# Expert down projection in 64-row output blocks, and a shorter final norm with the result stored in column halves from two queues

A Trainium2 kernel in raw Bass, reviewed for correctness before it was run.

## The reference

~~~python
import math
import jax, jax.numpy as jnp
from jax import lax
import numpy as np
D_MODEL = 1024
BATCH = 1
SEQ = 256
DEPTH = 2
CHUNK = 64
N_MIXERS = 3
ROPE_THETA = 500000.0
EPS = 1e-6
NEG = -1e30
SWA_HEADS = 16
SWA_KV_HEADS = 2
SWA_HEAD_DIM = 64
SWA_WINDOW = 128
SWA_WINDOW_CHUNKS = SWA_WINDOW // CHUNK
SWA_ROT_DIM = SWA_HEAD_DIM // 4
SWA_QKV_DIM = (SWA_HEADS + 2 * SWA_KV_HEADS) * SWA_HEAD_DIM
SSM_D_INNER = 2 * D_MODEL
SSM_HEAD_DIM = 64
SSM_HEADS = SSM_D_INNER // SSM_HEAD_DIM
SSM_GROUPS = 8
SSM_STATE = 128
SSM_CONV = 4
SSM_BLOCK = CHUNK
SSM_CONV_DIM = SSM_D_INNER + 2 * SSM_GROUPS * SSM_STATE
SSM_IN_DIM = SSM_D_INNER + SSM_CONV_DIM + SSM_HEADS
MLA_HEADS = 16
MLA_Q_RANK = 768
MLA_KV_RANK = 256
MLA_NOPE_DIM = 64
MLA_ROPE_DIM = 32
MLA_V_DIM = 64
MLA_Q_BLOCK = 128
MLA_DOWN_DIM = MLA_Q_RANK + MLA_KV_RANK + MLA_ROPE_DIM
D_FF = 3584
N_EXPERTS = 8
TOP_K = 2
kernel_name = 'hybrid_swa_ssd_mla_moe_trunk'
def rmsnorm(x, g):
    xf = x.astype(jnp.float32)
    y = xf * lax.rsqrt(jnp.mean(xf * xf, axis=-1, keepdims=True) + EPS)
    return (y * g.astype(jnp.float32)).astype(x.dtype)
def rope_tables(positions, rot_dim):
    inv_freq = ROPE_THETA ** (-jnp.arange(0, rot_dim, 2, dtype=jnp.float32) / rot_dim)
    ang = positions.astype(jnp.float32)[..., None] * inv_freq
    return jnp.cos(ang), jnp.sin(ang)
def _apply_rope(t, cos, sin):
    tf = t.astype(jnp.float32)
    t1, t2 = jnp.split(tf, 2, axis=-1)
    c = cos[:, :, None, :]
    s = sin[:, :, None, :]
    return jnp.concatenate([t1 * c - t2 * s, t2 * c + t1 * s], axis=-1).astype(t.dtype)
def _partial_rope(t, cos, sin):
    return jnp.concatenate([_apply_rope(t[..., :SWA_ROT_DIM], cos, sin), t[..., SWA_ROT_DIM:]], axis=-1)
def _band_chunks(t, n_back):
    n_chunks = t.shape[1]
    tp = jnp.pad(t, [(0, 0), (n_back, 0)] + [(0, 0)] * (t.ndim - 2))
    return jnp.concatenate([tp[:, j:j + n_chunks] for j in range(n_back + 1)], axis=2)
def swa_sink_attention(h, cos, sin, w_qkv, b_qkv, sinks, w_o):
    bsz, seq, _ = h.shape
    n_chunks = seq // CHUNK
    grp = SWA_HEADS // SWA_KV_HEADS
    n_back = SWA_WINDOW_CHUNKS - 1
    qkv = h @ w_qkv + b_qkv
    q, k, v = jnp.split(qkv, [SWA_HEADS * SWA_HEAD_DIM, (SWA_HEADS + SWA_KV_HEADS) * SWA_HEAD_DIM], axis=-1)
    q = _partial_rope(q.reshape(bsz, seq, SWA_HEADS, SWA_HEAD_DIM), cos, sin)
    k = _partial_rope(k.reshape(bsz, seq, SWA_KV_HEADS, SWA_HEAD_DIM), cos, sin)
    q = q.reshape(bsz, n_chunks, CHUNK, SWA_KV_HEADS, grp, SWA_HEAD_DIM)
    k = _band_chunks(k.reshape(bsz, n_chunks, CHUNK, SWA_KV_HEADS, SWA_HEAD_DIM), n_back)
    v = _band_chunks(v.reshape(bsz, n_chunks, CHUNK, SWA_KV_HEADS, SWA_HEAD_DIM), n_back)
    s = jnp.einsum('bcqkgd,bcskd->bckgqs', q, k, preferred_element_type=jnp.float32) * (SWA_HEAD_DIM ** -0.5)
    key_chunk = jnp.arange(n_chunks)[:, None] - n_back + jnp.arange(n_back + 1)[None, :]
    valid = jnp.repeat(key_chunk >= 0, CHUNK, axis=1)
    s = jnp.where(valid[None, :, None, None, None, :], s, NEG)
    sink = sinks.astype(jnp.float32).reshape(1, 1, SWA_KV_HEADS, grp, 1, 1)
    m = jnp.maximum(jnp.max(s, axis=-1, keepdims=True), sink)
    p = jnp.exp(s - m)
    p = p / (jnp.sum(p, axis=-1, keepdims=True) + jnp.exp(sink - m))
    o = jnp.einsum('bckgqs,bcskd->bcqkgd', p.astype(v.dtype), v)
    return o.reshape(bsz, seq, SWA_HEADS * SWA_HEAD_DIM) @ w_o
def _causal_dwconv(u, w, b):
    y = lax.conv_general_dilated(u, w[:, None, :].astype(u.dtype), window_strides=(1,), padding=[(SSM_CONV - 1, 0)], dimension_numbers=('NWC', 'WIO', 'NWC'), feature_group_count=u.shape[-1])
    return y + b
def _ssd_scan(x, dt, a, bm, cm):
    bsz, seq, grp, rep, hp = x.shape
    n_chunks = seq // SSM_BLOCK
    blk = SSM_BLOCK
    def to_chunks(t):
        return jnp.moveaxis(t.reshape(bsz, n_chunks, blk, *t.shape[2:]), 1, 0)
    causal = jnp.tril(jnp.ones((blk, blk), dtype=bool))
    def step(state, inp):
        xk, dtk, bk, ck = inp
        xf = xk.astype(jnp.float32)
        bf = bk.astype(jnp.float32)
        cf = ck.astype(jnp.float32)
        acum = jnp.cumsum(dtk * a, axis=1)
        seg = acum[:, :, None] - acum[:, None, :]
        decay = jnp.exp(jnp.where(causal[None, :, :, None, None], seg, -jnp.inf))
        cb = jnp.einsum('btgn,bsgn->btsg', cf, bf)
        xdt = xf * dtk[..., None]
        y_diag = jnp.einsum('btsgr,bsgrp->btgrp', cb[..., None] * decay, xdt)
        y_off = jnp.einsum('btgn,bgrpn->btgrp', cf, state) * jnp.exp(acum)[..., None]
        last = acum[:, -1]
        w_s = jnp.exp(last[:, None] - acum)
        new_state = state * jnp.exp(last)[..., None, None] + jnp.einsum('bsgn,bsgr,bsgrp->bgrpn', bf, w_s, xdt)
        return new_state, (y_diag + y_off).astype(xk.dtype)
    state0 = jnp.zeros((bsz, grp, rep, hp, bm.shape[-1]), jnp.float32)
    _, y = lax.scan(step, state0, (to_chunks(x), to_chunks(dt), to_chunks(bm), to_chunks(cm)))
    return jnp.moveaxis(y, 0, 1).reshape(x.shape)
def mamba2_ssd(h, w_in, conv_w, conv_b, dt_bias, a_log, d_skip, norm_g, w_out):
    bsz, seq, _ = h.shape
    rep = SSM_HEADS // SSM_GROUPS
    zxbcdt = h @ w_in
    z, xbc, dt = jnp.split(zxbcdt, [SSM_D_INNER, SSM_D_INNER + SSM_CONV_DIM], axis=-1)
    xbc = jax.nn.silu(_causal_dwconv(xbc, conv_w, conv_b))
    xs, bm, cm = jnp.split(xbc, [SSM_D_INNER, SSM_D_INNER + SSM_GROUPS * SSM_STATE], axis=-1)
    xs = xs.reshape(bsz, seq, SSM_GROUPS, rep, SSM_HEAD_DIM)
    bm = bm.reshape(bsz, seq, SSM_GROUPS, SSM_STATE)
    cm = cm.reshape(bsz, seq, SSM_GROUPS, SSM_STATE)
    dt = jax.nn.softplus(dt.astype(jnp.float32) + dt_bias.astype(jnp.float32)).reshape(bsz, seq, SSM_GROUPS, rep)
    a = -jnp.exp(a_log.astype(jnp.float32)).reshape(SSM_GROUPS, rep)
    y = _ssd_scan(xs, dt, a, bm, cm)
    y = y + xs * d_skip.reshape(SSM_GROUPS, rep)[..., None].astype(xs.dtype)
    y = y.reshape(bsz, seq, SSM_D_INNER)
    y = rmsnorm(y * jax.nn.silu(z), norm_g)
    return y @ w_out
def mla_attention(h, cos, sin, w_down, q_norm, kv_norm, w_uq, w_ukv, w_o):
    bsz, seq, _ = h.shape
    lat = h @ w_down
    c_q, c_kv, k_rope = jnp.split(lat, [MLA_Q_RANK, MLA_Q_RANK + MLA_KV_RANK], axis=-1)
    q = (rmsnorm(c_q, q_norm) @ w_uq).reshape(bsz, seq, MLA_HEADS, MLA_NOPE_DIM + MLA_ROPE_DIM)
    q_nope, q_rope = jnp.split(q, [MLA_NOPE_DIM], axis=-1)
    q_rope = _apply_rope(q_rope, cos, sin)
    kv = (rmsnorm(c_kv, kv_norm) @ w_ukv).reshape(bsz, seq, MLA_HEADS, MLA_NOPE_DIM + MLA_V_DIM)
    k_nope, v = jnp.split(kv, [MLA_NOPE_DIM], axis=-1)
    k_rope = _apply_rope(k_rope[:, :, None, :], cos, sin)[:, :, 0, :]
    scale = (MLA_NOPE_DIM + MLA_ROPE_DIM) ** -0.5
    n_blocks = seq // MLA_Q_BLOCK
    key_chunk = jnp.arange(seq) // CHUNK
    def to_blocks(t):
        return jnp.moveaxis(t.reshape(bsz, n_blocks, MLA_Q_BLOCK, *t.shape[2:]), 1, 0)
    def attend(args):
        qn, qr, idx = args
        q_chunk = (idx * MLA_Q_BLOCK + jnp.arange(MLA_Q_BLOCK)) // CHUNK
        s = (jnp.einsum('bqhd,bkhd->bhqk', qn, k_nope, preferred_element_type=jnp.float32) + jnp.einsum('bqhr,bkr->bhqk', qr, k_rope, preferred_element_type=jnp.float32)) * scale
        s = jnp.where(key_chunk[None, :] <= q_chunk[:, None], s, NEG)
        p = jax.nn.softmax(s, axis=-1)
        return jnp.einsum('bhqk,bkhd->bqhd', p.astype(v.dtype), v)
    o = lax.map(attend, (to_blocks(q_nope), to_blocks(q_rope), jnp.arange(n_blocks)))
    o = jnp.moveaxis(o, 0, 1).reshape(bsz, seq, MLA_HEADS * MLA_V_DIM)
    return o @ w_o
def swiglu(h, w_gu, w_down):
    g, u = jnp.split(h @ w_gu, 2, axis=-1)
    return (jax.nn.silu(g) * u) @ w_down
def moe_swiglu(h, w_router, w_gu, w_down):
    logits = (h @ w_router).astype(jnp.float32)
    top_v, top_i = lax.top_k(logits, TOP_K)
    gates = jax.nn.softmax(top_v, axis=-1)
    combine = jnp.sum(jax.nn.one_hot(top_i, N_EXPERTS, dtype=jnp.float32) * gates[..., None], axis=-2)
    combine = combine.astype(h.dtype)
    out = jnp.zeros_like(h)
    for e in range(N_EXPERTS):
        out = out + combine[..., e:e + 1] * swiglu(h, w_gu[e], w_down[e])
    return out
def setup_inputs(seed: int = 0) -> dict:
    key = jax.random.key(seed)
    ks = iter(jax.random.split(key, 48))
    def nrm(shape, fan_in):
        return jax.random.normal(next(ks), shape, jnp.float32) * (fan_in ** -0.5)
    def gain(shape):
        return 1.0 + 0.02 * jax.random.normal(next(ks), shape, jnp.float32)
    def small(shape, scale):
        return scale * jax.random.normal(next(ks), shape, jnp.float32)
    n_a = len(range(0, DEPTH, N_MIXERS))
    n_b = len(range(1, DEPTH, N_MIXERS))
    n_c = len(range(2, DEPTH, N_MIXERS))
    n_dense = len(range(0, DEPTH, 2))
    n_moe = len(range(1, DEPTH, 2))
    x = jax.random.normal(next(ks), (BATCH, SEQ, D_MODEL), jnp.float32)
    offset = jax.random.randint(next(ks), (BATCH, 1), 0, 1 << 16, dtype=jnp.int32)
    positions = offset + jnp.arange(SEQ, dtype=jnp.int32)[None, :]
    dt0 = jnp.exp(jax.random.uniform(next(ks), (n_b, SSM_HEADS), jnp.float32, minval=math.log(1e-3), maxval=math.log(1e-1)))
    ssm_dt_bias = dt0 + jnp.log(-jnp.expm1(-dt0))
    ssm_a_log = jnp.log(jax.random.uniform(next(ks), (n_b, SSM_HEADS), jnp.float32, minval=1.0, maxval=16.0))
    return {
        'x': x,
        'positions': positions,
        'ln_mix': gain((DEPTH, D_MODEL)),
        'ln_ffn': gain((DEPTH, D_MODEL)),
        'ln_final': gain((D_MODEL,)),
        'swa_w_qkv': nrm((n_a, D_MODEL, SWA_QKV_DIM), D_MODEL),
        'swa_b_qkv': small((n_a, SWA_QKV_DIM), 0.01),
        'swa_sinks': small((n_a, SWA_HEADS), 0.5),
        'swa_w_o': nrm((n_a, SWA_HEADS * SWA_HEAD_DIM, D_MODEL), SWA_HEADS * SWA_HEAD_DIM),
        'ssm_w_in': nrm((n_b, D_MODEL, SSM_IN_DIM), D_MODEL),
        'ssm_conv_w': nrm((n_b, SSM_CONV, SSM_CONV_DIM), SSM_CONV),
        'ssm_conv_b': small((n_b, SSM_CONV_DIM), 0.01),
        'ssm_dt_bias': ssm_dt_bias,
        'ssm_a_log': ssm_a_log,
        'ssm_d': gain((n_b, SSM_HEADS)),
        'ssm_norm': gain((n_b, SSM_D_INNER)),
        'ssm_w_out': nrm((n_b, SSM_D_INNER, D_MODEL), SSM_D_INNER),
        'mla_w_down': nrm((n_c, D_MODEL, MLA_DOWN_DIM), D_MODEL),
        'mla_q_norm': gain((n_c, MLA_Q_RANK)),
        'mla_kv_norm': gain((n_c, MLA_KV_RANK)),
        'mla_w_uq': nrm((n_c, MLA_Q_RANK, MLA_HEADS * (MLA_NOPE_DIM + MLA_ROPE_DIM)), MLA_Q_RANK),
        'mla_w_ukv': nrm((n_c, MLA_KV_RANK, MLA_HEADS * (MLA_NOPE_DIM + MLA_V_DIM)), MLA_KV_RANK),
        'mla_w_o': nrm((n_c, MLA_HEADS * MLA_V_DIM, D_MODEL), MLA_HEADS * MLA_V_DIM),
        'ffn_w_gu': nrm((n_dense, D_MODEL, 2 * D_FF), D_MODEL),
        'ffn_w_down': nrm((n_dense, D_FF, D_MODEL), D_FF),
        'moe_w_router': nrm((n_moe, D_MODEL, N_EXPERTS), D_MODEL),
        'moe_w_gu': nrm((n_moe, N_EXPERTS, D_MODEL, 2 * D_FF), D_MODEL),
        'moe_w_down': nrm((n_moe, N_EXPERTS, D_FF, D_MODEL), D_FF),
    }
def reference(x, positions, ln_mix, ln_ffn, ln_final, swa_w_qkv, swa_b_qkv, swa_sinks, swa_w_o, ssm_w_in, ssm_conv_w, ssm_conv_b, ssm_dt_bias, ssm_a_log, ssm_d, ssm_norm, ssm_w_out, mla_w_down, mla_q_norm, mla_kv_norm, mla_w_uq, mla_w_ukv, mla_w_o, ffn_w_gu, ffn_w_down, moe_w_router, moe_w_gu, moe_w_down):
    cos_a, sin_a = rope_tables(positions, SWA_ROT_DIM)
    cos_c, sin_c = rope_tables(positions, MLA_ROPE_DIM)
    h = x
    for i in range(DEPTH):
        hn = rmsnorm(h, ln_mix[i])
        kind, j = i % N_MIXERS, i // N_MIXERS
        if kind == 0:
            mix = swa_sink_attention(hn, cos_a, sin_a, swa_w_qkv[j], swa_b_qkv[j], swa_sinks[j], swa_w_o[j])
        elif kind == 1:
            mix = mamba2_ssd(hn, ssm_w_in[j], ssm_conv_w[j], ssm_conv_b[j], ssm_dt_bias[j], ssm_a_log[j], ssm_d[j], ssm_norm[j], ssm_w_out[j])
        else:
            mix = mla_attention(hn, cos_c, sin_c, mla_w_down[j], mla_q_norm[j], mla_kv_norm[j], mla_w_uq[j], mla_w_ukv[j], mla_w_o[j])
        h = h + mix
        hn = rmsnorm(h, ln_ffn[i])
        f = i // 2
        if i % 2 == 0:
            h = h + swiglu(hn, ffn_w_gu[f], ffn_w_down[f])
        else:
            h = h + moe_swiglu(hn, moe_w_router[f], moe_w_gu[f], moe_w_down[f])
    return rmsnorm(h, ln_final)
_drawn_inputs = setup_inputs
def setup_inputs(seed=0):
    import zlib
    import numpy as np
    out = dict(_drawn_inputs(seed))
    spreads = {}
    factors = {}
    for name, (base, spread) in spreads.items():
        noise = np.random.default_rng([zlib.crc32(name.encode()), seed]).standard_normal(out[name].shape)
        drawn = base * np.exp(spread * noise) if base else spread * noise
        out[name] = __import__('jax').numpy.asarray(drawn.astype(out[name].dtype))
    for name, factor in factors.items():
        out[name] = (out[name] * factor).astype(out[name].dtype)
    return out
~~~

## The kernel before

This version passed the check below.

Parts that the change does not touch are left out, as marked.

~~~python
import math
from contextlib import ExitStack
import numpy as np
import concourse.bass as bass
from concourse import mybir
ALU = mybir.AluOpType
ACT = mybir.ActivationFunctionType
F32 = mybir.dt.float32
F32R = mybir.dt.float32r
I32 = mybir.dt.int32
BF16 = mybir.dt.bfloat16
AXX = mybir.AxisListType.X
AXXY = mybir.AxisListType.XY
P = 128
T = 256
TT = T // P
D = 1024
KD = D // P
EPS = 1e-6
CH = 64
HEADS, KV, HD = 16, 2, 64
PAIRS = HEADS // 2
QKV = (HEADS + 2 * KV) * HD
ROT = HD // 4
NF = ROT // 2
THETA = 500000.0
FF = 3584
KF = FF // P
NJ = FF // 512
ALIGN = 512
DI = 2 * D
KI = DI // P
G, REP, N = 8, 4, 128
SH = G * REP
CONV = 4
CT = (DI + 2 * G * N) // P
E = 8
RING = 6
SPLIT = 3
FAR = 4096.0
SLOT = 2048
QUAD = 32
CAP = 96
SMALL = 64
ROUNDS = -(-T // SMALL)
RANK_AT = (7, 0, 3, 1, 4, 2, 5, 6)
LARGE = 3
GROUPS = tuple(CAP // QUAD if r < LARGE else SMALL // QUAD for r in RANK_AT)
ROUND_ROWS = E * CAP
BLOCKS = 4
STRIP = 128
SETS = ((0, 512), (4 * 512, 384))
SCRATCH = 2048
KT = FF // P
GU_CHUNKS = 2 * KD
DOWN_ROWS = 4
LAYER_CHUNKS = GU_CHUNKS + KT // DOWN_ROWS
ROUND_CHUNKS = E * LAYER_CHUNKS
FIRST_LAP = (2, 3, 4, 5, 6, 7, 8, 1, 9, 10, 11, 0)
LANES = len(FIRST_LAP) + 1
E_AT = 25600
HT_AT = E_AT + len(FIRST_LAP) * 4 * FF - 96 * 1024
# ... lines 63 to 76 left out
E_PLACE, E_FREES = expert_ring()
def build(nc, x, positions, ln_mix, ln_ffn, ln_final, swa_w_qkv, swa_b_qkv, swa_sinks, swa_w_o,
# ... lines 79 to 81 left out
    def sb(name, shape, dt=F32):
        align = ALIGN if math.prod(shape[1:]) >= ALIGN // 4 else 32
        return ctx.enter_context(nc.sbuf_tensor(name, shape, dt, align_bytes=align))
    def sem(name):
        return ctx.enter_context(nc.semaphore(name))
    with ctx:
# ... lines 88 to 110 left out
            stream.append([(block_of(ssm_w_out[0], 2 * c, 2, 0, D), 2, 0, D)])
        QKV0, WO0, FGU0 = 0, 6, 10
        FDN0 = FGU0 + 4 * NJ
        Z0 = FDN0 + KF // 2
        GR0, SO0, MOE0 = Z0 + 8, Z0 + 8 + 2 * G, Z0 + 8 + 2 * G + KI // 2
        assert len(stream) == MOE0 and MOE0 % RING == 0 and MOE0 % SPLIT == 0
        slot_loaded = [sem(f"slot_loaded{r}") for r in range(RING)]
        hi_ready = sem("hi_ready")
        lo_ready = sem("lo_ready")
        chunk_used = sem("chunk_used")
        def dense_load(queue, n):
            width = sum(p[3] for p in stream[n])
            for src, k, a, w in stream[n]:
                dst = ring[:, n % RING, 0:k * width].rearrange("p (k n) -> p k n", n=width)
                queue.dma_start(dst[:, :, a:a + w], src).then_inc(slot_loaded[n % RING], 16)
        def loads_until(n):
            return sum(16 * len(stream[m]) for m in range(n % RING, n + 1, RING))
        last_loaded = sem("last_loaded")
        e_loaded = [sem(f"e_loaded{r}") for r in range(LANES)]
        def loads_of(lane):
            return len(range(lane, ROUND_CHUNKS, LANES))
        def chunk(n, w):
            return tuple(v[:, n % r, 0:SLOT // w * w].rearrange("p (k n) -> p k n", n=w) for v, r in ((w_hi, SPLIT), (w_lo, RING)))
        h = sb("h", [P, TT, D])
        xs = sb("xs", [P, TT, D])
        ident = sb("ident", [P, P])
        masks = sb("masks", [P, 4, P])
        tri, tri_lt, ones = (masks[:, i] for i in range(3))
        cwT = masks[:, 3].rearrange("p (j c) -> p j c", j=CONV)
        gate_row = masks[:, 0:4].rearrange("p (i a) n -> p i (a n)", i=2)
        jlt = sb("jlt", [P, E, E])
# ... lines 142 to 149 left out
        pos_i = sb("pos_i", [P, TT], I32)
        st = sb("st", [P, 5, 8])
        trig = sb("trig", [P, 4, TT, 2 * NF])
        column = trig[:].rearrange("p a t f -> p (a t f)")
        sm = sb("sm", [P, TT, 4, HEADS])
        dts = sb("dts", [P, 12, 2 * SH])
        rt = sb("rt", [P, 16, TT * E])
        slot_row = dts[:, 0:8].rearrange("p (i a) b -> p i (a b)", i=2)
        second_share = dts[:, 8:12].rearrange("p a b -> p (a b)")
        sel = rt[:, 0:12].rearrange("p (t a) b -> p t (a b)", t=TT)
        acol = dts[:, 10:12].rearrange("p a b -> p (a b)")
        root_table = sb("root_table", [P, 8])
# ... lines 162 to 174 left out
        def phase(at=0, **shapes):
            with ExitStack() as held:
                if at:
                    held.enter_context(nc.sbuf_tensor(f"below_{next(iter(shapes))}", [P, at // 4], F32, align_bytes=32))
                return [held.enter_context(nc.sbuf_tensor(name, [P, *s[0]], s[1], align_bytes=32))[:]
# ... lines 180 to 199 left out
        S_BANKS = {(0, 0): (0, 1), (0, 1): (2, 3), (1, 0): (4, 5), (1, 1): (6, 7)}
        O_BANK = {(0, 0): 1, (0, 1): 3, (1, 0): 4, (1, 1): 6}
# ... lines 202 to 204 left out
        U, = phase(28160, U=((4, T + 3), F32))
# ... lines 206 to 208 left out
        XC = [xs[:, 0].rearrange("p (a b) -> p a b", b=T), xs[:, 1].rearrange("p (a b) -> p a b", b=T), XC_last]
        dtw, = phase(58368, dtw=((KD, SH), F32))
        yT_hi, yT_lo = phase(yT_hi=((KI, T), F32R), yT_lo=((KI, T), F32R))
        skip = rt[:, 10]
        dt_parts = acc[:, 0]
        m_sg, m_hT, xgT, shares_T = phase(
            m_sg=((3 * sum(w for _, w in SETS),), F32), m_hT=((KT, CAP), F32), xgT=((KD, CAP), F32), shares_T=((TT, P), F32))
        yg, final_gain = m_sg[:, 0:D], m_sg[:, D:2 * D]
        raw_hT, = phase(raw_hT=((KD, T), F32))
        ffn_gain, logits_T, cmp8, sel_first = phase(
            3 * 4 * sum(w for _, w in SETS), ffn_gain=((D,), F32), logits_T=((T,), F32), cmp8=((2, TT, E * E), F32),
            sel_first=((TT, SMALL), F32))
        part_masks = sm[:].rearrange("p a b c -> p (a b c)")
        top, bot, not_bot, upper, lower = (part_masks[:, i:i + 1] for i in range(5))
        of_head, of_group, fold = part_masks[:, 8:8 + REP], part_masks[:, 16:16 + G], part_masks[:, 32:32 + SH]
        bank = [ctx.enter_context(nc.psum_tensor(f"bank{i}", [P, 512], F32)) for i in range(8)]
        ROWS, DOWN = (0, 1), (6, 7)
        FIRST_AT = [(6, 0), (5, 0), (5, 1), (5, 2), (2, 0), (2, 1), (2, 2), (2, 3)]
        FIRST_DONE = (1, 2, 2, 2, 3, 3, 3, 3)
        first_rows = [bank[b][:, P * a:P * a + SMALL] for b, a in FIRST_AT]
        logits_T = logits_T[0:96 + E]
        counts, place = bank[0][:, 0:E], bank[7][:, 0:2 * E].rearrange("p (t e) -> p t e", t=TT)
        def of_part(t, q, part):
            return sm[:, t, q].rearrange("p (a x i) -> p x a i", a=2, x=2)[:, part]
        def inv_of(q):
            return st[:, q, 6:8]
        def e_slot(i):
            return e_ring[:, E_PLACE[i]:E_PLACE[i] + chunk_size(i)]
        def quad_of(q):
            return slice(q * QUAD, (q + 1) * QUAD)
        def rows_of(p):
            return GROUPS[p % E] * QUAD
        def banks_before(p):
            return 2 * sum(GROUPS[:p])
        def passed_before(p):
            return sum(2 * g - 1 for g in GROUPS[:p])
        def y_before(p):
            return sum(2 * (g - 1) for g in GROUPS[:p])
        def m_y_before(p):
            return sum(g - 2 for g in GROUPS[:p])
        def down_at(b, q):
            if b == 0:
                return quad_of(q // 2), slice(q % 2 * 512, (q % 2 + 1) * 512)
            return quad_of(2), slice(q * 256, (q + 1) * 256)
        def hidden_banks(p):
            return [(s, b) for s in range(2) for b in range(GROUPS[p])]
        def hidden_bank(s, b):
            return bank[3 * s + b][:, 0:SETS[s][1]]
        def hidden_rows(s, b):
            w = SETS[s][1]
            return m_sg[:, 3 * 512 * s + b * w:3 * 512 * s + (b + 1) * w]
        def columns_of(chunk, s, q):
            first, w = SETS[s]
            return chunk[:, first:first + BLOCKS * w].rearrange("p (m q v) -> p q m v", q=BLOCKS, v=STRIP)[:, q]
        def tiles_of(s):
            return slice(SETS[s][0] // P, SETS[s][0] // P + BLOCKS * SETS[s][1] // P)
        def place_of(head):
            return (head % 2) * PAIRS + head // 2
        x0_loaded, x1_loaded, ident_ready, gains0_loaded, gains0_T = map(
# ... lines 268 to 271 left out
        const_ready, vec_T, vec_sb = map(sem, ("const_ready", "vec_T", "vec_sb"))
        sq_done, var_done, sqrt_done, xs_done, xT_mm, hT_done, h_done = map(
            sem, ("sq_done", "var_done", "sqrt_done", "xs_done", "xT_mm", "hT_done", "h_done"))
        angle_done, trig_done, qkv_mm, qkv_sb, rope_done, qkT_mm, qkT_sb, s_mm, sm_sub, sm_exp = map(
            sem, ("angle_done", "trig_done", "qkv_mm", "qkv_sb", "rope_done", "qkT_mm", "qkT_sb", "s_mm",
# ... lines 277 to 307 left out
        def _(sp):
            sp.dma_start(gains0[0:16, :], ln_mix.rearrange("l (k p) -> (l k) p", p=P)).then_inc(gains0_loaded, 16)
            for n in range(SO0):
                if n == 2:
# ... lines 312 to 314 left out
                if n >= RING:
                    sp.wait_ge(chunk_used, n - RING + 1)
                dense_load(sp, n)
            def expert_load(e, i):
# ... lines 319 to 324 left out
                if i == ROUND_CHUNKS - 1:
                    half = DOWN_ROWS // 2 * D
                    sp.dma_start(e_slot(i)[:, 0:half], src[:, 0:half]).then_inc(e_loaded[i % LANES], 16)
                    sp.dma_start(e_slot(i)[:, half:], src[:, half:]).then_inc(last_loaded, 16)
                else:
                    sp.dma_start(e_slot(i), src).then_inc(e_loaded[i % LANES], 16)
            rounds = sp.alloc_register("rounds")
            sp.reg_mov(rounds, 1)
            with sp.Fori(0, rounds) as it:
                sp.wait_ge(round_free, it + 1)
                sp.wait_ge(c_dt_parts, 4)
                for i in range(3):
                    expert_load(0, i)
                sp.wait_ge(chunk_used, SO0)
                expert_load(0, 3)
                sp.wait_ge(c_abx, G)
                sp.wait_ge(chunk_used, MOE0 - 5)
                expert_load(0, 4)
                sp.wait_ge(chunk_used, MOE0 - 4)
                expert_load(0, 5)
                sp.wait_ge(chunk_used, MOE0 - 2)
                expert_load(0, 6)
                sp.wait_ge(c_y, G)
                sp.wait_ge(c_yThi, KI)
                sp.wait_ge(c_yTsb, KI)
                sp.wait_ge(c_norm, 1)
                expert_load(0, 7)
                sp.wait_ge(chunk_used, MOE0)
                for i in range(8, len(FIRST_LAP)):
                    expert_load(0, i)
                sp.wait_ge(r_order, 1)
                sp.reg_mov(rounds, sp.value_load(rounds_i[0:1, 0:1], min_val=1, max_val=ROUNDS))
                for p in range(E):
                    e = 0 if p == 0 else sp.value_load(order_i[0:1, p:p + 1], min_val=0, max_val=E - 1)
                    for i in range(max(p * LAYER_CHUNKS, len(FIRST_LAP)), (p + 1) * LAYER_CHUNKS):
                        sp.wait_ge(chunk_used, it * ROUND_CHUNKS + (MOE0 + E_FREES[i] + 1))
                        expert_load(e, i)
            for t in range(TT):
                sp.wait_ge(out_ready, t + 1)
                sp.dma_start(out[0, t * P:(t + 1) * P], xs[:, t]).then_inc(out_stored, 16)
            sp.wait_ge(out_stored, 16 * TT)
        @block.gpsimd
        def _(pool_e):
            pool_e.memset(ident[:], 0.0)
            pool_e.drain()
            pool_e.affine_select(out=ident[:], in_=ident[:], compare_op=ALU.not_equal, fill=1.0, base=0,
                                 pattern=[[-1, P]], channel_multiplier=1).then_inc(ident_ready, 1)
            pool_e.memset(mask_pair[:, 0:CH], 1.0)
            pool_e.memset(mask_pair[:, CH:], -1e30)
            pool_e.memset(tri, 1.0)
            pool_e.memset(tri_lt, 1.0)
            pool_e.memset(ones, 1.0)
            pool_e.memset(jlt[:], 1.0)
            for i in range(NF):
                pool_e.memset(invf[:, i:i + 1], float(np.float32(THETA ** (-2.0 * i / ROT))))
            pool_e.drain()
# ... lines 381 to 414 left out
        def _(act):
            for t, loaded in enumerate((x0_loaded, x1_loaded)):
                act.dma_start(h[:, t], x[0, t * P:(t + 1) * P]).then_inc(loaded, 16)
            for a, src in ((0, ln_ffn), (16, ssm_norm), (32, ssm_conv_b)):
                rows = src.rearrange("l (k p) -> (l k) p", p=P)
                act.dma_start(vecs[a:a + rows.shape[0], :], rows).then_inc(vec_loaded, 16)
            act.dma_start(cwr, ssm_conv_w[0].rearrange("j (k p) -> (j k) p", p=P)).then_inc(vec_loaded, 16)
            def load_roots(q):
                act.activation(root_table[:, q:q + 1], ident[:, q:q + 1], ACT.Sqrt)
            def norm(q, ready, counts):
                load_roots(q)
                for t in range(TT):
                    act.wait_ge(ready, counts[t])
                    act.activation(xs[:, t, :], h[:, t, :], ACT.Square,
                                   accum_out=st[:, q, t:t + 1]).then_inc(sq_done, 1)
                act.wait_ge(var_done, q + 1)
                act.activation(st[:, q, 4:6], st[:, q, 2:4], ACT.Sqrt).then_inc(sqrt_done, 1)
            split = [0]
            def ahead(n):
# ... lines 434 to 443 left out
            def square(q, t):
                act.activation(xs[:, t, :], h[:, t, :], ACT.Square, accum_out=st[:, q, t:t + 1]).then_inc(sq_done, 1)
            def norm_root(q):
                act.wait_ge(var_done, q + 1)
                act.activation(st[:, q, 4:6], st[:, q, 2:4], ACT.Sqrt).then_inc(sqrt_done, 1)
            def norm_hi(q, pieces=range(4)):
                for i in pieces:
# ... lines 451 to 533 left out
            for j in range(NJ + 1):
                for b in range(TT):
                    if j < NJ:
                        ahead(FGU0 + 4 * j + 3)
                        act.wait_ge(*((f_gate, j + 1), (chunk_used, FGU0 + 4 * j + 2))[b])
                        if j >= 1:
                            act.wait_ge(f_h, 2 * (j - 1) + b + 1)
                        act.activation(f_sg[:, b], bank[b][:], ACT.Silu, scale=inv_of(1)[:, b:b + 1]).then_inc(f_silu, 1)
                    else:
                        ahead(FDN0 + 1)
# ... lines 544 to 568 left out
            for n in range(4):
                for t in range(TT):
# ... lines 571 to 577 left out
                    act.activation(z[:, 2 * n:2 * n + 2, t], bank[i % 4][:].rearrange("p (g c) -> p g c", g=2),
                                   ACT.Silu, scale=inv_of(2)[:, t:t + 1]).then_inc(c_zs, 1)
            ahead(GR0 + 3)
            act.wait_ge(c_pad, 1)
            def decay_exponentials(g):
# ... lines 583 to 587 left out
                if g + 1 < G:
                    act.activation(decay_stat[:, (g + 1) % 2], decay_of, ACT.Copy,
                                   scale=of_group[:, g + 1:g + 2]).then_inc(c_stat, 1)
            for s in range(G + 2):
                tiles = (2 * s, 2 * s + 1, KI + s, KI + G + s)
                if s == G - 1:
                    ahead(SO0 + 1)
                if s < G:
# ... lines 596 to 606 left out
                    if s == 0:
                        act.wait_ge(c_parts, 1)
                        act.activation(decay_stat[:, 0], decay_of, ACT.Copy, scale=of_group[:, 0:1]).then_inc(c_stat, 1)
                    ahead(GR0 + 2 * s + (3 if s < G - 1 else 4))
                    if s >= 1:
# ... lines 612 to 627 left out
                if g >= 0:
                    act.wait_ge(c_gated, g + 1)
                    for k in range(2):
                        act.activation(yT_hi[:, 2 * g + k], yg_T[:, k], ACT.Copy,
                                       scale=vT[:, 32 + 2 * g + k:33 + 2 * g + k]).then_inc(c_yThi, 1)
                g = s - 1
                if 0 <= g < G:
# ... lines 635 to 637 left out
            act.wait_ge(c_var, 1)
            act.activation(st[:, 4, 4:6], st[:, 4, 2:4], ACT.Sqrt).then_inc(c_sqrt, 1)
            load_roots(3)
            act.wait_ge(h_done, 10)
# ... lines 642 to 650 left out
            square(3, 1)
            act.wait_ge(var_done, 4)
            act.activation(st[:, 3, 4:6], st[:, 3, 2:4], ACT.Sqrt).then_inc(sqrt_done, 1)
            act.activation(root_table[:, 5:6], ident[:, 5:6], ACT.Exp)
            act.wait_ge(r_max, 1)
            act.activation(rt[:, 2], rt[:, 1], ACT.Exp).then_inc(r_exp, 1)
            for k in range(KD):
                act.wait_ge(first_mm, FIRST_DONE[k])
                ins = act.activation(xgT[:, k, 0:SMALL], first_rows[k], ACT.Copy, scale=vT[:, 24 + k:25 + k])
                if k % 4 == 3:
                    ins.then_inc(xg_sb, 1)
            act.sem_inc(y_act, 6)
            act.activation(root_table[:, 6:7], ident[:, 6:7], ACT.Silu)
            act.sem_inc(gain_loaded, 16)
            act.wait_ge(r_rounds, 1)
            rounds = act.value_load(rounds_i[0:1, 0:1], min_val=1, max_val=ROUNDS)
            def expert(it, p):
                rows, at = rows_of(p + 1), hidden_banks(p)
                if p == 0:
                    act.wait_ge(gain_loaded, it * 16 + 16)
                for i, (s, b) in enumerate(at):
                    if i < len(at) - 1:
                        act.wait_ge(m_gate, it * passed_before(E) + (passed_before(p) + i + 1))
                    else:
# ... lines 675 to 678 left out
                for i in range(2):
                    act.wait_ge(xg_mm, it * (2 * E) + (2 * p + i + 1))
                    act.activation(xgT[:, 4 * i:4 * i + 4, 0:rows],
                                   bank[ROWS[i]][:, 0:4 * CAP].rearrange("p (a n) -> p a n", a=4)[:, :, 0:rows],
                                   ACT.Copy).then_inc(xg_sb, 1)
                if p == E - 1:
                    act.wait_ge(m_T, it * (2 * E) + 2 * E)
                    act.dma_start(final_gain, ln_final.partition_broadcast(P)).then_inc(gain_loaded, 16)
                for b in range(GROUPS[p] - 1):
                    if b < GROUPS[p] - 2:
                        act.wait_ge(m_y, it * m_y_before(E) + (m_y_before(p) + 1))
                    else:
                        act.wait_ge(chunk_used, it * ROUND_CHUNKS + (MOE0 + (p + 1) * LAYER_CHUNKS))
                    if b == 0:
                        act.wait_ge(back_mm, it * (2 * TT * E) + 2 * TT * (p + 1))
                    for q in (2, 3):
                        rows_at, columns = down_at(b, q)
                        act.activation(yg[rows_at, columns], bank[DOWN[b]][quad_of(q), 0:columns.stop - columns.start],
                                       ACT.Copy).then_inc(y_act, 1)
            with act.Fori(0, rounds) as it:
                for p in range(E):
                    expert(it, p)
            for n in range(2):
                for t in range(TT):
                    act.wait_ge(h_added, rounds * (2 * TT * E) + (2 * n + t + 1))
                    act.activation(xs[:, t, 512 * n:512 * (n + 1)], h[:, t, 512 * n:512 * (n + 1)], ACT.Square,
                                   accum_out=rt[:, 12, 2 * n + t:2 * n + t + 1]).then_inc(sq_final, 1)
            act.wait_ge(var_done, 5)
            act.activation(st[:, 4, 4:6], st[:, 4, 2:4], ACT.Sqrt).then_inc(sqrt_done, 1)
        @block.tensor
        def _(pe):
            def product(o, stat, mov, start, stop):
                pe.matmul(o, stat[0], mov[0], start=start, stop=False)
                pe.matmul(o, stat[0], mov[1], start=False, stop=False)
                return pe.matmul(o, stat[1], mov[0], start=False, stop=stop)
            def part(pair, *at):
                return tuple(v[(slice(None), *at)] for v in pair)
            def have(n):
                pe.wait_ge(lo_ready, n + 1)
            hTs = (hT_hi, hT_lo)
            def turn(b, n):
                for i in range(n):
                    pe.matmul(bank[b][:, 0:P], ident[:], ident[:], start=True, stop=True)
            pe.sem_inc(round_free, 1)
# ... lines 723 to 732 left out
            def norm_T(q):
                for t in range(TT):
                    pe.wait_ge(xs_done, t + 1)
                    for k in range(KD):
                        ins = pe.transpose(bank[4 + 2 * t + k // 4][:, (k % 4) * P:(k % 4 + 1) * P],
                                           xs[:, t, k * P:(k + 1) * P], ident[:])
                        if k % 4 == 3:
                            ins.then_inc(xT_mm, 1)
            def half_product(n, half, t, w, stat, o, start, stop):
                wv = part(chunk(n, w), slice(0, 4))
                for k in range(4):
                    ins = product(o, part(stat, 4 * half + k, slice(t * P, (t + 1) * P)), part(wv, k),
# ... lines 745 to 861 left out
            def times_1024(n, stat, outs, done, between=None):
                for half in range(2):
                    have(n + half)
                    for t in range(TT):
# ... lines 866 to 868 left out
                        if (half, t) == (0, 0) and between:
                            between()
            def first_1024(n, stat, outs, done, at, between):
                for t in range(TT):
                    for half in range(2):
                        have(n + half)
                        pe.wait_ge(hT_los, at + 2 * t + half + 1)
                        ins = half_product(n + half, half, t, 512, stat, outs[t], half == 0, half == 1)
                        if t == 1:
# ... lines 878 to 981 left out
            for s in range(G + 2):
# ... lines 983 to 1026 left out
                if 0 <= g < G:
# ... lines 1028 to 1045 left out
                    B_, C_ = XC[g % 3][:, 2], XC[g % 3][:, 3]
# ... lines 1047 to 1109 left out
            def expert(it, p):
# ... lines 1111 to 1122 left out
                def rows_of_tokens():
                    pe.wait_ge(gates_ready, 1)
                    for of, b in ((slots, DOWN[0]), (gates, DOWN[1])):
                        for i in range(2):
                            for t in range(TT):
                                at = slice(i * T + t * P, i * T + (t + 1) * P)
                                ins = pe.matmul(bank[b][:, at], of[:, i, t:t + 1].to_broadcast([P, P]), ident[:],
                                                start=True, stop=True)
                    ins.then_inc(row_mm, 1)
                def rows_back(t):
                    for n in range(2):
                        for q in range(4):
                            ins = pe.matmul(bank[DOWN[n]][quad_of(q), 0:512], shares_T[0:rows_of(p - 1), t, quad_of(q)],
                                            yg[0:rows_of(p - 1), 512 * n:512 * (n + 1)], start=True, stop=True,
                                            tile_position=(0, q * QUAD))
                        ins.then_inc(back_mm, 1)
                def up_or_gate(c, passed, free=None):
                    k, at = c % KD, hidden_banks(p)
                    have_e(c)
                    for i, (s, b) in enumerate(at):
                        if free and k == 0:
                            pe.wait_ge(free, it * banks_before(E) + (banks_before(p) + i + 1))
                        for q in range(BLOCKS):
                            ins = pe.matmul(hidden_bank(s, b)[quad_of(q)].rearrange("p (m v) -> p m v", v=STRIP),
                                            xgT[:, k, quad_of(b)], columns_of(e_slot(p * LAYER_CHUNKS + c), s, q),
                                            start=(k == 0), stop=(k == KD - 1), tile_position=(0, q * QUAD))
                        if k == KD - 1 and i < len(at) - 1:
                            ins.then_inc(passed, 1)
                    ins.then_inc(chunk_used, 1)
                def down(c):
                    have_e(GU_CHUNKS + c)
                    last = c == KT // DOWN_ROWS - 1
                    for b in range(groups - 1):
                        for r in range(DOWN_ROWS):
                            if (p, last, r) == (E - 1, True, DOWN_ROWS // 2):
                                pe.wait_ge(last_loaded, it * 16 + 16)
                            wv = e_slot(p * LAYER_CHUNKS + GU_CHUNKS + c)[:, r * D:(r + 1) * D]
                            for q in range(4):
                                rows, columns = down_at(b, q)
                                ins = pe.matmul(bank[DOWN[b]][quad_of(q), 0:columns.stop - columns.start],
                                                m_hT[:, DOWN_ROWS * c + r, rows], wv[:, columns],
                                                start=(c == 0 and r == 0), stop=(last and r == DOWN_ROWS - 1),
                                                tile_position=(0, q * QUAD))
                        if last and b < groups - 2:
                            ins.then_inc(m_y, 1)
                    ins.then_inc(chunk_used, 1)
                pe.wait_ge(xg_sb, it * (2 * E) + (2 * p + 2))
                for k in range(KD):
                    if k == 4:
                        pe.wait_ge(y_act, it * y_before(E) + (6 + y_before(p)))
                        pe.wait_ge(y_dve, it * y_before(E) + (6 + y_before(p)))
                    if p > 0 and k == 4:
                        pe.wait_ge(shares_ready, it * E + p)
                    if p > 0 and k in (4, 6):
                        pe.wait_ge(h_added, it * (2 * TT * E) + (2 * TT * p + k - 4))
                    up_or_gate(k, m_gate)
                    if p > 0 and k in (4, 6):
                        rows_back(k // 2 - 2)
# ... lines 1181 to 1190 left out
                    pe.wait_ge(rows_held, it + 1)
                else:
                    pe.wait_ge(h_added, it * (2 * TT * E) + (2 * TT * p + 2 * TT))
                pe.wait_ge(m_T, it * (2 * E) + (2 * p + 1))
                for c in range(4):
                    down(c)
                pe.wait_ge(m_T, it * (2 * E) + (2 * p + 2))
                for c in range(4, KT // DOWN_ROWS):
                    down(c)
            with pe.Fori(0, rounds) as it:
                for p in range(E):
                    expert(it, p)
                pe.wait_ge(xg_sb, it * (2 * E) + (2 * E + 2))
                pe.wait_ge(shares_ready, it * E + E)
                for n in range(2):
                    pe.wait_ge(y_dve, it * y_before(E) + (6 + y_before(E - 1) + n + 1))
                    pe.wait_ge(y_act, it * y_before(E) + (6 + y_before(E - 1) + n + 1))
                    for t in range(TT):
                        pe.matmul(bank[2 * n + t][:], shares_T[0:rows_of(E - 1), t], yg[0:rows_of(E - 1), 512 * n:512 * (n + 1)],
                                  start=True, stop=True).then_inc(back_mm, 1)
                pe.wait_ge(h_added, it * (2 * TT * E) + (2 * TT * E + 2 * TT))
                pe.sem_inc(round_free, 1)
        @block.vector
        def _(dve):
            def variance(n, src, var):
                dve.tensor_scalar(src[:, 2:4], src[:, 0:2], 1.0 / n, EPS, ALU.mult, ALU.add).then_inc(var, 1)
            def root(q, n, src, var, rooted, v_inc, rooted_at):
                variance(n, src, var)
                return inverse(src, rooted, rooted_at)
            def inverse(src, rooted, rooted_at, ready=None):
                v, r, i, u = (src[:, 2 * a:2 * a + 2] for a in (1, 2, 3, 0))
                dve.wait_ge(rooted, rooted_at)
                dve.reciprocal(i, r)
                dve.drain()
                dve.tensor_tensor(u, i, i, ALU.mult)
# ... lines 1226 to 1235 left out
            def norm(q, gain_at):
                dve.wait_ge(sq_done, 2 * q + 2)
                i = root(q, D, st[:, q], var_done, sqrt_done, 1, q + 1)
                for t in range(TT):
                    dve.tensor_scalar(xs[:, t, :], h[:, t, :], i[:, t:t + 1], None, ALU.mult).then_inc(xs_done, 1)
                for t in range(TT):
                    for k in (0, 4):
# ... lines 1243 to 1381 left out
            def out_lo(part, t):
                dve.wait_ge(o_sb, 2 * part + t + 1)
                at = (slice(None), slice(4 * part, 4 * part + 4), slice(t * P, (t + 1) * P))
                dve.tensor_tensor(oT_lo[at], bank[O_BANK[part, t]][:].rearrange("p (a b) -> p a b", b=P),
                                  oT_hi[at].bitcast(F32), ALU.subtract).then_inc(o_los, 1)
            largest(0, 0)
            largest(0, 1)
# ... lines 1389 to 1743 left out
            def token_rows(it):
                dve.wait_ge(row_mm, it + 1)
                dve.tensor_copy(slot_row.rearrange("p i t -> p (i t)"), bank[DOWN[0]][:])
                dve.tensor_copy(gate_row.rearrange("p i t -> p (i t)"), bank[DOWN[1]][:]).then_inc(rows_held, 1)
                dve.drain()
            def selections(p):
# ... lines 1750 to 1767 left out
            def added(it, p, n, t, b):
                dve.wait_ge(back_mm, it * (2 * TT * E) + (2 * TT * (p + 1) + b + 1))
                hh = h[:, t, 512 * n:512 * (n + 1)]
                dve.tensor_tensor(hh, hh, bank[(2 * n + t) if p == E - 1 else DOWN[n]][:], ALU.add).then_inc(h_added, 1)
            def expert(it, p):
                at = hidden_banks(p)
                if p > 0:
                    for t in range(TT):
# ... lines 1776 to 1781 left out
                for s in range(2):
                    for b in range(GROUPS[p]):
                        i = at.index((s, b))
                        dve.wait_ge(m_silu, it * banks_before(E) + (banks_before(p) + i + 1))
                        if i < len(at) - 1:
                            dve.wait_ge(m_up, it * passed_before(E) + (passed_before(p) + i + 1))
                        else:
                            dve.wait_ge(chunk_used, it * ROUND_CHUNKS + (MOE0 + p * LAYER_CHUNKS + GU_CHUNKS))
                        ins = dve.tensor_tensor(hidden_rows(s, b), hidden_rows(s, b), hidden_bank(s, b), ALU.mult)
                    ins.then_inc(m_h, 1)
                    dve.drain()
                    for b in range(GROUPS[p]):
                        ins = dve.transpose(m_hT[:, tiles_of(s), quad_of(b)],
                                            hidden_rows(s, b).rearrange("p (m i r) -> p m r i", i=QUAD, r=DOWN_ROWS))
                    ins.then_inc(m_T, 1)
                for b in range(GROUPS[p] - 1):
                    if b < GROUPS[p] - 2:
                        dve.wait_ge(m_y, it * m_y_before(E) + (m_y_before(p) + 1))
                    else:
                        dve.wait_ge(chunk_used, it * ROUND_CHUNKS + (MOE0 + (p + 1) * LAYER_CHUNKS))
                    for q in (0, 1):
                        rows_at, columns = down_at(b, q)
                        dve.tensor_copy(yg[rows_at, columns], bank[DOWN[b]][quad_of(q), 0:columns.stop - columns.start]
                                        ).then_inc(y_dve, 1)
            with dve.Fori(0, rounds) as it:
                for p in range(E):
                    expert(it, p)
                for n in range(2):
                    for t in range(TT):
                        added(it, E - 1, n, t, 2 * n + t)
            dve.wait_ge(sq_final, 4)
            dve.tensor_tensor(st[:, 4, 0:2], rt[:, 12, 0:2], rt[:, 12, 2:4], ALU.add)
            dve.drain()
            i = root(4, D, st[:, 4], var_done, sqrt_done, 1, 5)
            dve.wait_ge(gain_loaded, rounds * 16 + 16)
            for t in range(TT):
                dve.scalar_tensor_tensor(xs[:, t], h[:, t], i[:, t:t + 1], final_gain, ALU.mult,
                                         ALU.mult).then_inc(out_ready, 1)
_INS = ["x", "positions", "ln_mix", "ln_ffn", "ln_final", "swa_w_qkv", "swa_b_qkv", "swa_sinks", "swa_w_o",
        "ssm_w_in", "ssm_conv_w", "ssm_conv_b", "ssm_dt_bias", "ssm_a_log", "ssm_d", "ssm_norm", "ssm_w_out",
        "ffn_w_gu", "ffn_w_down", "moe_w_router", "moe_w_gu", "moe_w_down"]
def kernel(**inputs):
    import concourse.bacc as bacc
    from concourse.bass_utils import run_bass_kernel_spmd
    nc = bacc.Bacc("TRN2", target_bir_lowering=False, num_devices=1,
                   dynamic_dma_scratch_size=SCRATCH)
    arrays, args = {}, {}
    for name in _INS:
        a = np.ascontiguousarray(inputs[name])
        arrays[name + "_in"] = a
        args[name] = nc.dram_tensor(name + "_in", a.shape, mybir.dt.from_np(a.dtype), kind="ExternalInput").ap()
    args["out"] = nc.dram_tensor("out", (1, T, D), F32, kind="ExternalOutput").ap()
    build(nc, **args)
# ... lines 1835 to 1837 left out
~~~

## The change

The first 64 token rows of each expert's down projection are now computed as two 64-row blocks, one per half of the columns, instead of four 32-row blocks. That halves those matmuls and evacuations: VectorE copies the left half and ScalarE the right half. The last expert's return product can then start each column half on one semaphore. In the final norm the mean and epsilon are folded into one instruction and a scale on the square root, and the result is scaled and stored by 512-column halves from the SP and ACT queues.

~~~diff
--- before.py
+++ after.py
@@ -122,8 +122,13 @@
             width = sum(p[3] for p in stream[n])
             for src, k, a, w in stream[n]:
                 dst = ring[:, n % RING, 0:k * width].rearrange("p (k n) -> p k n", n=width)
                 queue.dma_start(dst[:, :, a:a + w], src).then_inc(slot_loaded[n % RING], 16)
+        def store_half(queue, n):
+            for t in range(TT):
+                queue.wait_ge(out_ready, 2 * t + n + 1)
+                queue.dma_start(out[0, t * P:(t + 1) * P, 512 * n:512 * (n + 1)], xs[:, t, 512 * n:512 * (n + 1)]
+                                ).then_inc(out_stored, 16)
         def loads_until(n):
             return sum(16 * len(stream[m]) for m in range(n % RING, n + 1, RING))
         last_loaded = sem("last_loaded")
         e_loaded = [sem(f"e_loaded{r}") for r in range(LANES)]
@@ -242,15 +247,15 @@
             return 2 * sum(GROUPS[:p])
         def passed_before(p):
             return sum(2 * g - 1 for g in GROUPS[:p])
         def y_before(p):
-            return sum(2 * (g - 1) for g in GROUPS[:p])
+            return sum(2 * g - 3 for g in GROUPS[:p])
         def m_y_before(p):
             return sum(g - 2 for g in GROUPS[:p])
         def down_at(b, q):
             if b == 0:
-                return quad_of(q // 2), slice(q % 2 * 512, (q % 2 + 1) * 512)
-            return quad_of(2), slice(q * 256, (q + 1) * 256)
+                return slice(0, SMALL), slice(q * 512, (q + 1) * 512), slice(q * SMALL, (q + 1) * SMALL)
+            return quad_of(2), slice(q * 256, (q + 1) * 256), quad_of(q)
         def hidden_banks(p):
             return [(s, b) for s in range(2) for b in range(GROUPS[p])]
         def hidden_bank(s, b):
             return bank[3 * s + b][:, 0:SETS[s][1]]
@@ -358,12 +363,10 @@
                     e = 0 if p == 0 else sp.value_load(order_i[0:1, p:p + 1], min_val=0, max_val=E - 1)
                     for i in range(max(p * LAYER_CHUNKS, len(FIRST_LAP)), (p + 1) * LAYER_CHUNKS):
                         sp.wait_ge(chunk_used, it * ROUND_CHUNKS + (MOE0 + E_FREES[i] + 1))
                         expert_load(e, i)
-            for t in range(TT):
-                sp.wait_ge(out_ready, t + 1)
-                sp.dma_start(out[0, t * P:(t + 1) * P], xs[:, t]).then_inc(out_stored, 16)
-            sp.wait_ge(out_stored, 16 * TT)
+            store_half(sp, 0)
+            sp.wait_ge(out_stored, 16 * 2 * TT)
         @block.gpsimd
         def _(pool_e):
             pool_e.memset(ident[:], 0.0)
             pool_e.drain()
@@ -690,11 +693,11 @@
                     else:
                         act.wait_ge(chunk_used, it * ROUND_CHUNKS + (MOE0 + (p + 1) * LAYER_CHUNKS))
                     if b == 0:
                         act.wait_ge(back_mm, it * (2 * TT * E) + 2 * TT * (p + 1))
-                    for q in (2, 3):
-                        rows_at, columns = down_at(b, q)
-                        act.activation(yg[rows_at, columns], bank[DOWN[b]][quad_of(q), 0:columns.stop - columns.start],
+                    for q in ((1,), (2, 3))[b]:
+                        rows_at, columns, at = down_at(b, q)
+                        act.activation(yg[rows_at, columns], bank[DOWN[b]][at, 0:columns.stop - columns.start],
                                        ACT.Copy).then_inc(y_act, 1)
             with act.Fori(0, rounds) as it:
                 for p in range(E):
                     expert(it, p)
@@ -703,9 +706,10 @@
                     act.wait_ge(h_added, rounds * (2 * TT * E) + (2 * n + t + 1))
                     act.activation(xs[:, t, 512 * n:512 * (n + 1)], h[:, t, 512 * n:512 * (n + 1)], ACT.Square,
                                    accum_out=rt[:, 12, 2 * n + t:2 * n + t + 1]).then_inc(sq_final, 1)
             act.wait_ge(var_done, 5)
-            act.activation(st[:, 4, 4:6], st[:, 4, 2:4], ACT.Sqrt).then_inc(sqrt_done, 1)
+            act.activation(st[:, 4, 4:6], st[:, 4, 2:4], ACT.Sqrt, scale=1.0 / D).then_inc(sqrt_done, 1)
+            store_half(act, 1)
         @block.tensor
         def _(pe):
             def product(o, stat, mov, start, stop):
                 pe.matmul(o, stat[0], mov[0], start=start, stop=False)
@@ -1156,14 +1160,14 @@
                         for r in range(DOWN_ROWS):
                             if (p, last, r) == (E - 1, True, DOWN_ROWS // 2):
                                 pe.wait_ge(last_loaded, it * 16 + 16)
                             wv = e_slot(p * LAYER_CHUNKS + GU_CHUNKS + c)[:, r * D:(r + 1) * D]
-                            for q in range(4):
-                                rows, columns = down_at(b, q)
-                                ins = pe.matmul(bank[DOWN[b]][quad_of(q), 0:columns.stop - columns.start],
+                            for q in range((2, 4)[b]):
+                                rows, columns, at = down_at(b, q)
+                                ins = pe.matmul(bank[DOWN[b]][at, 0:columns.stop - columns.start],
                                                 m_hT[:, DOWN_ROWS * c + r, rows], wv[:, columns],
                                                 start=(c == 0 and r == 0), stop=(last and r == DOWN_ROWS - 1),
-                                                tile_position=(0, q * QUAD))
+                                                tile_position=(0, at.start))
                         if last and b < groups - 2:
                             ins.then_inc(m_y, 1)
                     ins.then_inc(chunk_used, 1)
                 pe.wait_ge(xg_sb, it * (2 * E) + (2 * p + 2))
@@ -1202,10 +1206,9 @@
                     expert(it, p)
                 pe.wait_ge(xg_sb, it * (2 * E) + (2 * E + 2))
                 pe.wait_ge(shares_ready, it * E + E)
                 for n in range(2):
-                    pe.wait_ge(y_dve, it * y_before(E) + (6 + y_before(E - 1) + n + 1))
-                    pe.wait_ge(y_act, it * y_before(E) + (6 + y_before(E - 1) + n + 1))
+                    pe.wait_ge((y_dve, y_act)[n], it * y_before(E) + (6 + y_before(E)))
                     for t in range(TT):
                         pe.matmul(bank[2 * n + t][:], shares_T[0:rows_of(E - 1), t], yg[0:rows_of(E - 1), 512 * n:512 * (n + 1)],
                                   start=True, stop=True).then_inc(back_mm, 1)
                 pe.wait_ge(h_added, it * (2 * TT * E) + (2 * TT * E + 2 * TT))
@@ -1798,26 +1801,36 @@
                     if b < GROUPS[p] - 2:
                         dve.wait_ge(m_y, it * m_y_before(E) + (m_y_before(p) + 1))
                     else:
                         dve.wait_ge(chunk_used, it * ROUND_CHUNKS + (MOE0 + (p + 1) * LAYER_CHUNKS))
-                    for q in (0, 1):
-                        rows_at, columns = down_at(b, q)
-                        dve.tensor_copy(yg[rows_at, columns], bank[DOWN[b]][quad_of(q), 0:columns.stop - columns.start]
+                    for q in ((0,), (0, 1))[b]:
+                        rows_at, columns, at = down_at(b, q)
+                        dve.tensor_copy(yg[rows_at, columns], bank[DOWN[b]][at, 0:columns.stop - columns.start]
                                         ).then_inc(y_dve, 1)
             with dve.Fori(0, rounds) as it:
                 for p in range(E):
                     expert(it, p)
                 for n in range(2):
                     for t in range(TT):
                         added(it, E - 1, n, t, 2 * n + t)
             dve.wait_ge(sq_final, 4)
-            dve.tensor_tensor(st[:, 4, 0:2], rt[:, 12, 0:2], rt[:, 12, 2:4], ALU.add)
-            dve.drain()
-            i = root(4, D, st[:, 4], var_done, sqrt_done, 1, 5)
+            u, v, r, i = (st[:, 4, 2 * a:2 * a + 2] for a in range(4))
+            dve.scalar_tensor_tensor(v, rt[:, 12, 0:2], D * EPS, rt[:, 12, 2:4], ALU.add, ALU.add).then_inc(var_done, 1)
+            dve.wait_ge(sqrt_done, 5)
+            dve.reciprocal(i, r)
+            dve.drain()
+            dve.tensor_tensor(u, i, i, ALU.mult)
+            dve.drain()
+            dve.scalar_tensor_tensor(u, u, -0.5 / D, v, ALU.mult, ALU.mult)
+            dve.drain()
+            dve.scalar_tensor_tensor(i, u, 1.5, i, ALU.add, ALU.mult)
+            dve.drain()
             dve.wait_ge(gain_loaded, rounds * 16 + 16)
             for t in range(TT):
-                dve.scalar_tensor_tensor(xs[:, t], h[:, t], i[:, t:t + 1], final_gain, ALU.mult,
-                                         ALU.mult).then_inc(out_ready, 1)
+                for n in range(2):
+                    half = slice(512 * n, 512 * (n + 1))
+                    dve.scalar_tensor_tensor(xs[:, t, half], h[:, t, half], i[:, t:t + 1], final_gain[:, half], ALU.mult,
+                                             ALU.mult).then_inc(out_ready, 1)
 _INS = ["x", "positions", "ln_mix", "ln_ffn", "ln_final", "swa_w_qkv", "swa_b_qkv", "swa_sinks", "swa_w_o",
         "ssm_w_in", "ssm_conv_w", "ssm_conv_b", "ssm_dt_bias", "ssm_a_log", "ssm_d", "ssm_norm", "ssm_w_out",
         "ffn_w_gu", "ffn_w_down", "moe_w_router", "moe_w_gu", "moe_w_down"]
 def kernel(**inputs):
~~~

## The check

The check is the build for the chip, then a run in the instruction-level simulator with its race detector on. The run must end, and the outputs must be finite and agree with the reference within bounds. The ways it can end:

A. it passes
B. a data race: two accesses to the same memory (SBUF, PSUM or DRAM) that nothing orders, a PSUM bank conflict among them
C. a semaphore race: a wait that different increments can meet, or an increment or clear that is not ordered with a wait and can change what the wait sees
D. deadlock or hang: instructions wait on each other for ever, whether the build finds the cycle, the simulator stops, or the run times out
E. NaN or inf turns up in an output or on the way
F. wrong values: finite, but they differ from the reference by more than the check allows
G. a read of memory that was never written or still holds another tile's data, or an access out of bounds
H. the build refuses the kernel: no space, an operand or instruction that the hardware rules do not allow, or a check of the builder such as low-precision accumulation
I. the chip stops the program with an error

## The review, before the run

**Down-projection geometry.** For b = 0, `down_at` gives rows 0:64 of `m_hT`, columns `q*512`, and PSUM partitions 0:64 or 64:128 of bank 6. `tile_position=(0, at.start)` is (0,0) or (0,64), which matches where each output starts. Each matmul has M = 64 and N = 512 fp32, which is one bank. The two accumulation groups sit in quadrants 0–1 and 2–3. Per the Trainium skill's PSUM page, `first_mm` clears bank × written quadrants, so neither start wipes the other. Every expert has at least two groups, so the transposes fill `m_hT[..., 0:64]`. The b = 1 geometry is unchanged.

**Evacuation.** VectorE copies bank 6 partitions 0:64 to `yg[0:64, 0:512]`. ScalarE copies partitions 64:128 to `yg[0:64, 512:1024]`. The engines read disjoint quadrants and write disjoint bytes. With b = 1 rows 64:96, all of `yg` is covered.

**Counts.** `GROUPS` is (2,3,2,3,2,3,2,2). Each engine increments once for g = 2 and 1 + 2 = 3 times for g = 3, which is `2 * g - 3`; a round totals 14. The wait at `k == 4`, `6 + y_before(p)`, therefore still means every earlier copy. `m_y` still increments once per three-group expert, so `m_y_before` holds.

**Last expert.** GROUPS[7] = 2, so each engine makes one copy. `pe.wait_ge((y_dve, y_act)[n], ... 6 + y_before(E))` asks for exactly that copy. n = 0 reads VectorE's columns and n = 1 reads ScalarE's.

PE no longer waits for ScalarE before n = 0. It then writes banks 0 and 1, whose earlier readers are covered by the `xg_sb` and `m_T` waits. ScalarE may still be reading bank 6, which these matmuls do not write. `back_mm` can pass ScalarE's threshold early, but a `wait_ge` fed by increments on one engine's matmuls, which complete in order, stays sound. Both copies are waited for before the round ends.

**Reuse of `m_sg`.** `yg` overlays the first two hidden blocks. The copies follow `chunk_used` or `m_y`, which PE raises only after the `m_T` waits. The next expert's Silu follows `m_gate`, which PE raises after both y waits and `rows_back`. ScalarE's `back_mm` wait and VectorE's `added` protect the previous `yg`.

**Names.** `at` is rebound in the ACT and DVE `expert` functions only after its last visible use as the bank list. In `down` it is local. The new locals `u`, `v`, `r` would only hurt if hidden DVE code used outer names alike.

**Final norm.** v = S0 + D·EPS + S1, and ScalarE takes sqrt(v/D). The Newton step uses u = i²·(−0.5/D)·v and then i = (u + 1.5)·i, which equals the old formula. The slices of `st[:, 4]` are u 0:2, v 2:4, r 4:6 and i 6:8; ScalarE reads 2:4 and writes 4:6. `rt[:, 12]` is indexed `2 * n + t`, so 0:2 plus 2:4 adds the halves per token tile. `var_done` and `sqrt_done` each still reach 5. Dependent VectorE steps have drains, and v returns through ScalarE's semaphore.

**Stores.** VectorE increments `out_ready` in the order (0,0), (0,1), (1,0), (1,1). The waits `2 * t + n + 1` are 1 and 3 on SP, 2 and 4 on ACT. Four DMAs add 64 to `out_stored`, and SP waits for `16 * 2 * TT` = 64. Only the full total meets that wait, so sharing the semaphore between queues is harmless. The output slices are disjoint. ScalarE's Square writes to `xs` precede VectorE's through `sq_final`.

**Least trusted place.** The 64-column matmul tile at column 64 relies on the builder accepting it, and hidden code might still unpack `down_at` as two values. The tile is aligned to its width and matches its output partition, and no visible caller is left over.

Chances: A 0.91, B 0.025, C 0.01, D 0.01, E 0.005, F 0.01, G 0.005, H 0.02, I 0.005.

Forecast: A

## The result

The version passed the check. It also gave the right result on a Trainium2 chip.

## Which parts matter

Each of these was run through the same check:

- the change without its part at lines 362 to 696 (from `for t in range(TT):`) of the kernel before: was refused by the build ("ValueError: too many values to unpack (expected 2) /   line 1849, in kernel: build(nc, **args) /   line 419, in build: @block.scalar")
- the change without its part at lines 1802 to 1819 (from `for q in (0, 1):`) of the kernel before: was refused by the build ("ValueError: too many values to unpack (expected 2) /   line 1837, in kernel: build(nc, **args) /   line 1216, in build: @block.vector")

## Why

The version passed, so the question is what keeps each changed place in order.

**Copy counts.** After the change, a two-group expert gives one copy per engine and a three-group expert gives 1 + 2 = 3. `y_before` says `2 * g - 3`, which is 1 and 3. With five two-group and three three-group experts, a round adds 14 on each of `y_dve` and `y_act`. The old `2 * (g - 1)` would total 22, so PE would come to wait for values that never arrive (not run).

**The last expert.** The old pair of waits asked for `6 + y_before(E - 1) + n + 1`. With the new counts that is 21 for n = 1 in the first trip, while each engine reaches only 20, so leaving them would hang PE (not run). The new line `pe.wait_ge((y_dve, y_act)[n], it * y_before(E) + (6 + y_before(E)))` asks for 20. It names one engine per half because the split is now by columns: VectorE writes `yg[0:64, 0:512]` and ScalarE writes `yg[0:64, 512:1024]`. Swapping the two names would let PE read a half that nothing had ordered (not run). Rows 64:96 of `yg` are not written by this expert, but its return product reads only `rows_of(E - 1)` = 64 rows.

**Bank 6.** Both engines may read it together. They start at partitions 0 and 64 and take 64 partitions each, so their 32-partition quadrants differ. The Trainium skill's page "PSUM — Partial Sum Buffer" says that accesses by two engines to different quadrants of a bank run clean, and that a starting matmul clears the written-bits only in the quadrants it writes. The two accumulation groups therefore do not clear each other, and `tile_position=(0, at.start)` agrees with the output partition.

**Final norm.** With S the sum of squares, v is S + D·EPS. ScalarE takes its root with `scale=1.0 / D`, so r is the root of S/D + EPS. The step `-0.5 / D` times v gives −0.5·(S/D + EPS), the factor that a Newton step for the inverse root needs. Leaving −0.5 without the division would make the correction 1024 times too large (not run). `sqrt_done` orders ScalarE's write of r before the reciprocal.

**Stores.** VectorE increments `out_ready` in the order t0 left, t0 right, t1 left, t1 right. SP waits for 1 and 3 and ACT for 2 and 4, from `2 * t + n + 1`. The old `t + 1` would have let SP store t1's left half at count 2, before it was written (not run). The last wait, `16 * 2 * TT` = 64, is the full total of four DMAs, so the mixing of two queues on `out_stored` does no harm. A wait for 32 could be met with stores still in flight (not run).

**What the runs show.** Both runs with a part left out stopped in the build with "too many values to unpack (expected 2)". The first restored the old ScalarE loop together with the old SP stores, and the second the old VectorE loop together with the old final norm; in each the old loop meets the three-value `down_at`. This proves that the helper and these callers must change together.

**What is not settled.** Those builds stopped at the unpacking, so no run tests the counts, the drains, the norm algebra or the store thresholds by removal. The starting values of `y_dve` and `back_mm` are in lines left out.

## On a chip

A simulator pass alone leaves open whether two engines reading bank 6 at once in different quadrants is clean on silicon; the Trainium skill's PSUM page says different quadrants ran clean and that the chip does not arbitrate a real collision. Here the chip run also gave the right result, which agrees with that, but nothing shown says how often it was run or how closely the reads overlapped.

## The review in hindsight

The forecast of A was right. The step that decided it was the count: from `GROUPS` it worked out one or three copies per engine, matched that to `2 * g - 3`, totalled 14 a round, and then saw that `6 + y_before(E)` "asks for exactly that copy". The quadrant argument for bank 6, the algebra of the norm and the 1, 3 / 2, 4 thresholds closed the other main suspicions.

Its least trusted place was well chosen. It feared that "hidden code might still unpack `down_at` as two values". The two runs with a part left out show that exactly this error is what a leftover caller gives, and the pass shows that no such caller runs during the build.

One statement is too broad: "With b = 1 rows 64:96, all of `yg` is covered." Even a three-group expert fills only rows 0:96, which are all that its return product reads. A two-group expert has no b = 1 copy, and it is safe because both return products read only as many rows as `rows_of` gives, 64 there. Writing that down would have closed the question of stale rows, which the review passes over. It does not alter the verdict.

## What to carry to other kernels

When a geometry helper gains a return value, change every caller in the same edit: each run here with one engine's old evacuation loop left in place was refused by the build. When two engines evacuate one PSUM bank together, give them different 32-partition quadrants, since the hardware does not arbitrate a clash within one. When several DMAs in flight together share a completion semaphore, wait only for their full total, because a smaller value does not say which transfer has landed.
